# A change to a kernel

A Trainium2 kernel in raw Bass. Each change is traced through the code before it is run; then its result is given, and at the end why.

## The inputs

From the reference program:

~~~python
D_MODEL = 2048
BATCH = 1
SEQ = 256
DEPTH = 1
N_HEADS = 16
QK_NOPE_DIM = 128
QK_ROPE_DIM = 64
V_HEAD_DIM = 128
Q_LORA_RANK = 768
KV_LORA_RANK = 512
CONV_CHANNELS = D_MODEL
CONV_WIDTH = 31
CONV_PAD = CONV_WIDTH // 2
D_FF = 5632
ROPE_THETA = 10000.0
NORM_EPS = 1e-6
Q_BLOCK = 128
POS_OFFSET_MAX = 1024
COLS_CONV = 2 * CONV_CHANNELS
COLS_QDOWN = Q_LORA_RANK
COLS_KVDOWN = KV_LORA_RANK
COLS_KROPE = QK_ROPE_DIM
COLS_GATE_CONV = D_MODEL
COLS_GATE_MLA = D_MODEL
IN_COLS = COLS_CONV + COLS_QDOWN + COLS_KVDOWN + COLS_KROPE + COLS_GATE_CONV + COLS_GATE_MLA
IN_SPLITS = list(np.cumsum([COLS_CONV, COLS_QDOWN, COLS_KVDOWN, COLS_KROPE, COLS_GATE_CONV]).tolist())
kernel_name = "hybrid_conformer_mla_gated_encoder"
~~~

The reference program's inputs, by name, type and shape:

~~~text
x: float32 [1, 256, 2048]
positions: int32 [1, 256]
ffn1_norm_g: float32 [1, 2048]
ffn1_w_gate: float32 [1, 2048, 5632]
ffn1_w_up: float32 [1, 2048, 5632]
ffn1_w_down: float32 [1, 5632, 2048]
mix_norm_g: float32 [1, 2048]
w_in: float32 [1, 2048, 9536]
conv_w_dw: float32 [1, 31, 2048]
conv_b_dw: float32 [1, 2048]
conv_ln_g: float32 [1, 2048]
conv_ln_b: float32 [1, 2048]
conv_w_pw_out: float32 [1, 2048, 2048]
mla_q_norm_g: float32 [1, 768]
mla_w_uq: float32 [1, 768, 3072]
mla_kv_norm_g: float32 [1, 512]
mla_w_ukv: float32 [1, 512, 4096]
mla_w_o: float32 [1, 2048, 2048]
w_out: float32 [1, 2048, 2048]
ffn2_norm_g: float32 [1, 2048]
ffn2_w_gate: float32 [1, 2048, 5632]
ffn2_w_up: float32 [1, 2048, 5632]
ffn2_w_down: float32 [1, 5632, 2048]
final_norm_g: float32 [2048]
~~~

## The kernel

This version passes the check below. Parts that the changes do not touch are left out, as marked.

~~~python
from contextlib import ExitStack
import numpy as np
import concourse.bass as bass
from concourse import mybir
F32 = mybir.dt.float32
F32R = mybir.dt.float32r
I32 = mybir.dt.int32
ALU = mybir.AluOpType
ACT = mybir.ActivationFunctionType
AX = mybir.AxisListType
P = 128
T = 256
D = 2048
KT = D // P
# ... lines 15 to 17 left out
PAIRS = N_HEADS // 2
# ... lines 19 to 21 left out
KVT = KV_RANK // P
# ... lines 23 to 27 left out
EPS = 1e-6
WIDE = 512
DEEP = 2
SLOTS = 4
UNIT = WIDE * DEEP
AHEAD = SLOTS
# ... lines 34 to 38 left out
        self.kind, self.stage, self.i, self.width, self.deep, self.u0 = kind, stage, i, width, deep, u0
        self.n = deep // DEEP
        self.last = u0 + self.n - 1
        self.pair = 0
        self.act_before = 0
        self.dve_before = 0
# ... lines 45 to 54 left out
class Plan:
    def __init__(self):
        self.groups, self.turns, self.units = [], [], []
# ... lines 58 to 98 left out
        self.ends = {g.last: n for n, g in enumerate(self.groups)}
# ... lines 100 to 107 left out
    def add(self, kind, stage, i, width, deep):
        g = Group(kind, stage, i, width, deep, self.u)
        g.act_before, g.dve_before = self.acts, self.dves
# ... lines 111 to 129 left out
    def stage(self, name):
        return [g for g in self.groups if g.stage == name]
    def at(self, name):
        return self.stage(name)[0].u0
def encoder(nc, streams, xt_in, x_in, pos_in, gains_in, final_in, taps_in, const_in, freq_in, out):
    plan = Plan()
    groups, turns, units = plan.groups, plan.turns, plan.units
    n_units = len(units)
    H0 = plan.heads
    M0 = plan.at("mla_out")
    with ExitStack() as ctx:
        def sb(name, shape, dt=F32, stack=ctx):
            return stack.enter_context(nc.sbuf_tensor(name, shape, dt))
        def sem(name):
            return ctx.enter_context(nc.semaphore(name))
        raw = sb("raw", [P, SLOTS, UNIT])
        w_hi = sb("w_hi", [P, SLOTS, UNIT], F32R)
        w_lo = sb("w_lo", [P, SLOTS, UNIT], F32R)
        x = sb("x", [P, 2, D])
        h = sb("h", [P, KT, 2, T], F32R)
        identity = sb("identity", [P, P])
        gains = sb("gains", [P, 5 * KT + QT + KVT, 1])
        taps = sb("taps", [P, KT, TAPS + 1])
        pos_i = sb("pos_i", [P, 2], I32)
        pos_f = sb("pos_f", [P, 2])
        freq = sb("freq", [P, 2, ROPE])
        trig = sb("trig", [P, 2, 2, ROPE])
        sums = sb("sums", [P, 8, 2, 4])
# ... lines 158 to 163 stand in the diff
        rstd_ln = sb("rstd_ln", [P, 2])
        neg_mean = sb("neg_mean", [P, 2])
        row_max = sb("row_max", [P, 2, 2])
        row_sum = sb("row_sum", [P, 2, 2])
# ... lines 168 to 173 left out
        angle = sb("angle", [P, 2, 2, ROPE], F32, outs)
        laps = sb("laps", [P, 2, 2, ROPE], F32, outs)
        outs.close()
        prod = sb("prod", [P, 2, WIDE])
# ... lines 178 to 184 stand in the diff
        outs.close()
        outs = ExitStack()
        x0_squares = sb("x0_squares", [P, 2, D], F32, outs)
        sb("before_xt", [P, FT * 2 * T - KT * T - 2 * D], F32, outs)
        xt = sb("xt", [P, KT, T], F32, outs)
        outs.close()
        padded = sb("padded", [P, KT, T + 2 * PAD])
# ... lines 192 to 194 left out
        attn = sb("attn", [P, KT, 2, T], F32R, outs)
# ... lines 196 to 210 left out
        sig_mla = sb("sig_mla", [P, 2, D])
        outs = ExitStack()
        conv_tok = sb("conv_tok", [P, 2, D], F32, outs)
# ... lines 214 to 221 left out
        at = 0
        for name, n in (("ffn1", KT), ("mix", KT), ("ffn2", KT), ("ln_g", KT), ("ln_b", KT), ("q", QT), ("kv", KVT)):
            gain[name] = gains[:, at:at + n, :]
            at += n
        bank = [ctx.enter_context(nc.psum_tensor(f"bank{n}", [P, WIDE], F32)) for n in range(6)]
# ... lines 227 to 232 stand in the diff
        x_loaded = sem("x_loaded")
        small_loaded = sem("small_loaded")
        final_loaded = sem("final_loaded")
        hi_ready = sem("hi_ready")
        lo_ready = sem("lo_ready")
        unit_used = sem("unit_used")
        by_act = sem("by_act")
        by_dve = sem("by_dve")
# ... lines 241 to 244 left out
        squared = sem("squared")
        var_ready = sem("var_ready")
        root_ready = sem("root_ready")
        factor_ready = sem("factor_ready")
# ... lines 249 to 251 left out
        table_loaded = sem("table_loaded")
        xt_hi = sem("xt_hi")
        xt_lo = sem("xt_lo")
# ... lines 255 to 275 left out
        mean_ready = sem("mean_ready")
        ln_squared = sem("ln_squared")
        ln_scaled = sem("ln_scaled")
        ln_hi = sem("ln_hi")
# ... lines 280 to 285 stand in the diff
        def banks(g):
            return bank[2 * g.pair], bank[2 * g.pair + 1]
        def columns_of(g):
            return slice(WIDE * g.i, WIDE * (g.i + 1))
        def freed(g):
            return (by_act, g.act_before + 2) if g.kind in ON_ACT else (by_dve, g.dve_before + 2)
# ... lines 292 to 294 left out
        STAT = {"x0": 1, "mix": 2, "kv": 3, "q": 4, "ln": 5, "ffn2": 6, "final": 7}
        SQUARED = {"mix": 8, "kv": 10, "q": 12, "ffn2": 20, "final": 28}
        NEXT_STAT = {"ffn1_down": "mix", "w_out": "ffn2", "ffn2_down": "final"}
        FACTOR_OF = {"ffn1_up": "x0", "conv_in": "mix", "ffn2_up": "ffn2"}
        NEXT_GAIN = {"ffn1_down": "mix", "w_out": "ffn2"}
        FACTOR = {"ffn1_down": 0.5, "w_out": 1.0, "ffn2_down": 0.5}
        KV_END, Q_END = plan.stage("latents")[0].last, plan.stage("latents")[2].last
# ... lines 302 to 307 stand in the diff
        def taps_due(u):
            n = int(0.85 * max(0, min(u, QR0) - CONV0)) + max(0, u - H0 - 4)
            open_groups = sum(u >= g.last + 7 for g in plan.stage("conv_in") if g.kind == "glu")
            return min(n, TAPS * open_groups, N_TAPS)
# ... lines 312 to 319 left out
        @block.sync
        def _(sp):
            def load(u):
                stage, at, n = units[u]
# ... lines 324 to 336 stand in the diff
            sp.dma_start(pos_i[:, :], pos_in).then_inc(small_loaded, 16)
            for u in range(KT // DEEP, n_units):
                if u == plan.at("ffn2_up") + 8:
# ... lines 340 to 351 stand in the diff
                n = units[u][2]
                j = u % SLOTS
                act.wait_ge(raw_loaded[j], 16 * (u // SLOTS + 1))
                if u >= SLOTS:
                    act.wait_ge(unit_used, u + 1 - SLOTS)
                act.activation(w_hi[:, j, 0:n], raw[:, j, 0:n], ACT.Copy).then_inc(hi_ready, 1)
            def take_root(name):
                act.wait_ge(var_ready, STAT[name])
                act.activation(root[:, :], var[:, :], ACT.Sqrt).then_inc(root_ready, 1)
            squares = [0]
            def square(src, dst, acc, kept=1):
                if squares[0] > kept:
                    act.wait_ge(squared, squares[0] - kept)
                squares[0] += 1
                act.activation(dst, src, ACT.Square, accum_out=acc).then_inc(squared, 1)
            def finish(n):
                g = groups[n]
                cols = columns_of(g)
                if g.kind in ("gate", "glu_gate"):
                    func = ACT.Silu if g.kind == "gate" else ACT.Sigmoid
                    act.wait_ge(unit_used, g.last + 1)
                    act.wait_ge(by_dve, g.dve_before)
                    act.wait_ge(factor_ready, STAT[FACTOR_OF[g.stage]])
                    if squares[0]:
                        act.wait_ge(squared, squares[0])
                    for tt in range(2):
                        act.activation(opened[:, tt, :], banks(g)[tt][:, :], func,
                                       scale=rstd[:, tt:tt + 1]).then_inc(by_act, 1)
                elif g.kind in ("sig_conv", "sig_mla"):
                    dst = sig_conv if g.kind == "sig_conv" else sig_mla
                    act.wait_ge(unit_used, g.last + 1)
                    act.wait_ge(factor_ready, STAT["mix"])
                    if g.kind == "sig_mla":
                        act.wait_ge(turned, plan.k_turn + 1)
                    for tt in range(2):
                        act.activation(dst[:, tt, cols], banks(g)[tt][:, :], ACT.Sigmoid,
                                       scale=rstd[:, tt:tt + 1]).then_inc(by_act, 1)
                elif g.kind in ("resid", "final"):
                    stat = STAT[NEXT_STAT[g.stage]]
                    for tt in range(2):
                        act.wait_ge(by_dve, g.dve_before + tt + 1)
                        square(x[:, tt, cols], opened[:, tt, :], sums[:, stat, tt, g.i:g.i + 1])
                elif g.kind == "kv":
                    for tt in range(2):
                        act.wait_ge(by_dve, g.dve_before + tt + 1)
                        square(prod[:, tt, :], opened[:, tt, :], sums[:, STAT["kv"], tt, 0:1])
                elif g.kind == "q1":
                    for tt in range(2):
                        act.wait_ge(by_dve, g.dve_before + tt + 1)
                        square(cq_raw[:, tt, :], conv_squares[:, 0:Q_RANK], sums[:, STAT["q"], tt, 0:1], 0)
            def take_turns(n):
                g = groups[n]
                for b in range(g.turns):
# ... lines 405 to 411 left out
                    elif g.kind in ("resid", "kv", "q1"):
                        dst, col = {"kv": (c_kv, "kv"), "q1": (c_q, "q"), "resid": (h, NEXT_GAIN.get(g.stage))}[g.kind]
                        for r in range(2):
                            act.activation(dst[:, k + r, 0, :], pair[:, r, :], ACT.Copy,
                                           scale=gain[col][:, k + r, :]).then_inc(turn_hi, 1)
# ... lines 417 to 420 left out
            def take_late_turns():
                act.wait_ge(turned, plan.q_turn + 1)
                for r in range(2):
                    act.activation(c_q[:, 4 + r, 0, :], turned_bank[plan.q_turn % 2][:, r * T:(r + 1) * T], ACT.Copy,
                                   scale=gain["q"][:, 4 + r, :]).then_inc(turn_hi, 1)
# ... lines 426 to 431 left out
            def make_tap(n):
# ... lines 433 to 450 left out
                for r in range(4):
                    m = 4 * i + r
                    act.activation(conv_prod[made % 2][:, r, :], padded[:, m, t:t + T], ACT.Copy,
                                   scale=taps[:, m, t:t + 1]).then_inc(tap_made, 1)
# ... lines 455 to 461 left out
            def attend_scale(p):
                for j in range(2):
                    act.wait_ge(inv_ready, 2 * p + j + 1)
                    for q in range(2):
                        cols = slice(q * T, (q + 1) * T)
                        act.activation(probs[:, j, cols], probs[:, j, cols], ACT.Copy,
                                       scale=row_inv[:, j, q:q + 1]).then_inc(probs_ready, 1)
            def attend_turn(p):
                for j in range(2):
                    n = plan.probs_turn + 2 * p + j
                    act.wait_ge(turned, n + 1)
                    act.activation(probs_t[:, j, :], turned_bank[n % 2][:, :], ACT.Copy).then_inc(turn_hi, 1)
            def attend_out(p):
# ... lines 475 to 477 left out
                for j in range(2):
                    act.activation(attn[:, 2 * p + j, 0, :], out_bank[:, j * T:(j + 1) * T], ACT.Copy).then_inc(head_hi, 1)
            def keep_keys(s):
                act.wait_ge(unit_used, H0 + 4 * s + 3)
                if s:
                    act.wait_ge(scores_ready, 2 * s)
                act.activation(k_nope[:, :, :].rearrange("p j t -> p (j t)"), k_bank[:, :], ACT.Copy).then_inc(k_copied, 1)
            def keep_values(s):
                act.wait_ge(unit_used, H0 + 4 * s + 4)
                if s > 1:
                    act.wait_ge(value_summed, s - 1)
                act.activation(value[:, s % 2, :, :].rearrange("p k d -> p (k d)"), v_bank[:, :],
                               ACT.Copy).then_inc(v_copied, 1)
            def fore(n):
# ... lines 492 to 494 left out
                act.activation(conv_tok[:, tt, WIDE * i:WIDE * (i + 1)], turned_bank[t % 2][:, :], ACT.Copy,
                               accum_out=sums[:, 0, tt, i:i + 1]).then_inc(turn_hi, 1)
            def deviate(i):
                if i:
                    act.wait_ge(ln_squared, 2 * i)
                for tt in range(2):
                    act.activation(opened[:, tt, :], conv_tok[:, tt, WIDE * i:WIDE * (i + 1)], ACT.Square,
                                   bias=neg_mean[:, tt:tt + 1],
                                   accum_out=sums[:, STAT["ln"], tt, i:i + 1]).then_inc(ln_squared, 1)
            def back(n):
                t = plan.back_turn + n
                act.wait_ge(turned, t + 1)
                if n > 1:
                    act.wait_ge(ln_lo, n - 1)
                for r in range(2):
                    k = 2 * n + r
# ... lines 511 to 547 stand in the diff
                    attend_scale(s - 1)
                if (s == PAIRS + 1 and part == 0) or (2 <= s <= PAIRS and part == 1):
                    attend_out(s - 2)
                if part == 2 and 0 <= s < PAIRS:
                    keep_keys(s)
# ... lines 553 to 556 left out
                if FORE <= u - AHEAD < FORE + 8:
                    fore(u - AHEAD - FORE)
                if u == FORE + AHEAD + 9:
                    act.wait_ge(mean_ready, 1)
                    deviate(0)
                    deviate(1)
                if u == FORE + AHEAD + 10:
                    deviate(2)
                    deviate(3)
                if u == FORE + AHEAD + 11:
# ... lines 567 to 579 stand in the diff
                fixed_hi, fixed_lo = fixed
                moving_hi, moving_lo = moving
                pe.matmul(dst, fixed_hi, moving_hi, start=first, stop=False)
                pe.matmul(dst, fixed_hi, moving_lo, start=False, stop=False)
                return pe.matmul(dst, fixed_lo, moving_hi, start=False, stop=last)
            def turn(n, src, first_column):
                if n > 1:
                    pe.wait_ge(*turn_freed(n - 2))
                for r in range(2):
                    for tt in range(2):
                        c = first_column + r * P
                        last = pe.transpose(turned_bank[n % 2][:, r * T + tt * P:r * T + (tt + 1) * P],
                                            src[:, tt, c:c + P], identity[:, :])
                last.then_inc(turned, 1)
            def turn_group(n):
                g = groups[n]
                if n == 1:
                    pe.wait_ge(small_loaded, 64)
                if g.kind in ("up", "glu", "resid"):
                    pe.wait_ge(by_dve, g.dve_before + 2)
# ... lines 600 to 611 left out
            def late_turns():
# ... lines 613 to 617 left out
                for tt in range(2):
                    last = pe.transpose(turned_bank[n % 2][:, tt * P:(tt + 1) * P],
                                        k_rot[:, tt, :, :].rearrange("p d c -> p (d c)"), identity[:, :])
                last.then_inc(turned, 1)
# ... lines 622 to 628 left out
            def wait_banks(n):
# ... lines 630 to 639 left out
                elif n > 2:
                    pe.wait_ge(*freed(groups[n - 3]))
            def wait_stationary(g, k):
                if g.stage == "ffn1_up":
                    pe.wait_ge(xt_lo, k + 2)
                elif g.stage in ("ffn1_down", "ffn2_down"):
                    pe.wait_ge(turn_lo, low_turned(g.stage[:4] + "_up", ("up",), k))
                elif g.stage == "conv_in":
                    pe.wait_ge(turn_lo, low_turned("ffn1_down", ("resid",), k))
                elif g.stage == "q_rope":
                    t = turns[plan.q_turn]
                    pe.wait_ge(turn_lo, t.lo_before + t.lo)
                elif g.stage == "mla_out":
                    pe.wait_ge(head_lo, k + 2)
                elif g.stage == "conv_out":
                    pe.wait_ge(ln_lo, k // 2 + 1)
                elif g.stage == "w_out":
                    pe.wait_ge(turn_lo, low_turned("conv_out", ("merge",), k))
                elif g.stage == "ffn2_up":
                    pe.wait_ge(turn_lo, low_turned("w_out", ("resid",), k))
# ... lines 660 to 676 stand in the diff
                g = plan.stage("q_rope")[p // 4]
                pe.wait_ge(turn_hi, turns[g.turn + p % 4 // 2].hi_before + 1)
                if p:
                    pe.wait_ge(exp_ready, 4 * p)
                else:
                    pe.wait_ge(*freed(groups[plan.first_mla - 3]))
                for j in range(2):
                    for q in range(2):
                        cols = slice(q * P, (q + 1) * P)
                        dst = scores[j][:, q * T:(q + 1) * T]
                        pe.matmul(dst, q_nope[:, j, cols], k_nope[:, j, :], start=True, stop=False)
                        last = pe.matmul(dst, q_rope[:, p, 0, cols], k_rope[:, j, :], start=False, stop=True)
                    last.then_inc(scores_ready, 1)
            def attend_turn(p):
                for j in range(2):
# ... lines 692 to 694 left out
                    for q in range(2):
                        for k in range(2):
                            last = pe.transpose(turned_bank[n % 2][:, k * T + q * P:k * T + (q + 1) * P],
                                                probs[:, j, q * T + k * P:q * T + (k + 1) * P], identity[:, :])
                    last.then_inc(turned, 1)
            def attend_values(p):
# ... lines 701 to 704 left out
                else:
                    pe.wait_ge(*freed(groups[plan.first_mla - 1]))
                t = turns[plan.probs_turn + 2 * p + 1]
                pe.wait_ge(turn_hi, t.hi_before + 1)
                for j in range(2):
                    for k in range(2):
                        last = pe.matmul(out_bank[:, j * T:(j + 1) * T], value[:, p % 2, k, j * P:(j + 1) * P],
                                         probs_t[:, j, k * T:(k + 1) * T], start=(k == 0), stop=(k == 1))
                last.then_inc(value_summed, 1)
            def block_of(u, k):
                cols = slice(k * P, (k + 1) * P)
                return w_hi[:, u % SLOTS, cols], w_lo[:, u % SLOTS, cols]
            def head_pair(s):
# ... lines 718 to 720 left out
                pe.wait_ge(q_copied, s) if s else pe.wait_ge(*freed(groups[plan.first_mla - 2]))
                for j in range(2):
                    pe.wait_ge(lo_ready, u + j + 1)
                    for k in range(QT):
                        last = multiply(q_bank[:, j * T:(j + 1) * T], block_of(u + j, k),
                                        (c_q[:, k, 0, :], c_q[:, k, 1, :]), k == 0, k == QT - 1)
                    last.then_inc(unit_used, 1)
# ... lines 728 to 731 left out
                pe.wait_ge(lo_ready, u + 3)
                pe.wait_ge(k_copied, s) if s else pe.wait_ge(*freed(groups[plan.first_mla - 2]))
                for j in range(2):
                    for k in range(KVT):
                        last = multiply(k_bank[:, j * T:(j + 1) * T], block_of(u + 2, KVT * j + k),
                                        (c_kv[:, k, 0, :], c_kv[:, k, 1, :]), k == 0, k == KVT - 1)
                last.then_inc(unit_used, 1)
                pe.wait_ge(lo_ready, u + 4)
                pe.wait_ge(v_copied, s) if s else pe.wait_ge(*freed(groups[plan.first_mla - 1]))
                slot = (u + 3) % SLOTS
                for tt in range(2):
                    tokens = slice(tt * P, (tt + 1) * P)
                    for k in range(KVT):
                        cols = slice(2 * P * k, 2 * P * (k + 1))
                        last = multiply(v_bank[:, tt * T:(tt + 1) * T], (c_kv[:, k, 0, tokens], c_kv[:, k, 1, tokens]),
                                        (w_hi[:, slot, cols], w_lo[:, slot, cols]), k == 0, k == KVT - 1)
                last.then_inc(unit_used, 1)
# ... lines 749 to 753 left out
            def fore(n):
# ... lines 755 to 758 left out
                for r in range(4):
                    last = pe.transpose(turned_bank[t % 2][:, r * P:(r + 1) * P],
                                        conv[:, 4 * i + r, tt * P:(tt + 1) * P], identity[:, :])
                last.then_inc(turned, 1)
            def back(n):
# ... lines 764 to 770 stand in the diff
                    continue
                if u == M0:
                    attend_scores(PAIRS - 1)
                if u in plan.starts:
                    wait_banks(plan.starts[u])
                    g = groups[plan.starts[u]]
                wide_unit(u, g)
                turn_after(u)
                if u == Q_END + LATE_TURN_AFTER:
# ... lines 780 to 784 left out
                if u == M0 + 4:
                    attend_values(PAIRS - 1)
                if FORE <= u < FORE + 8:
                    fore(u - FORE)
# ... lines 789 to 794 stand in the diff
            def linked(ins):
                st[0] += 1
                ins.then_inc(stat_step, 1)
                dve.wait_ge(stat_step, st[0])
            def split_unit(u):
                n, j = units[u][2], u % SLOTS
                dve.wait_ge(hi_ready, u + 1)
                dve.tensor_tensor(w_lo[:, j, 0:n], raw[:, j, 0:n], w_hi[:, j, 0:n], ALU.subtract).then_inc(lo_ready, 1)
            def variance(name, parts, dim):
                stat = STAT[name]
                if name == "x0":
                    dve.wait_ge(x0_squared, 2)
                elif name == "ln":
                    dve.wait_ge(ln_squared, 8)
                else:
                    dve.wait_ge(squared, SQUARED[name])
                src = sums[:, stat, :, 0]
                if parts > 1:
                    linked(dve.tensor_reduce(total[:, :], sums[:, stat, :, 0:parts], AX.X, ALU.add))
                    src = total[:, :]
                dve.tensor_scalar(var[:, :], src, 1.0 / dim, EPS, ALU.mult, ALU.add).then_inc(var_ready, 1)
            def factor(name, dst):
                n = STAT[name]
                dve.wait_ge(var_ready, n)
                dve.wait_ge(root_ready, n)
                linked(dve.reciprocal(dst[:, :], root[:, :]))
                linked(dve.tensor_tensor(root[:, :], dst[:, :], dst[:, :], ALU.mult))
                linked(dve.tensor_tensor(root[:, :], root[:, :], var[:, :], ALU.mult))
                linked(dve.tensor_scalar(root[:, :], root[:, :], -0.5, 1.5, ALU.mult, ALU.add))
                dve.tensor_tensor(dst[:, :], dst[:, :], root[:, :], ALU.mult).then_inc(factor_ready, 1)
                dve.wait_ge(factor_ready, n)
# ... lines 826 to 830 left out
            def finish(n):
# ... lines 832 to 834 left out
                b, cols = banks(g), columns_of(g)
                dve.wait_ge(unit_used, g.last + 1)
                if g.kind in ("up", "glu"):
                    prod_free(g)
                    dve.wait_ge(by_act, groups[n - 1].act_before + 2)
                    for tt in range(2):
                        dve.scalar_tensor_tensor(out=prod[:, tt, :], in0=b[tt][:, :], scalar=rstd[:, tt:tt + 1],
                                                 in1=opened[:, tt, :], op0=ALU.mult, op1=ALU.mult).then_inc(by_dve, 1)
                elif g.kind in ("resid", "final"):
                    if g.stage == "ffn1_down" and g.i == 0:
                        dve.wait_ge(x_loaded, 64)
# ... lines 846 to 962 left out
            def take_tap(n):
# ... lines 964 to 975 left out
                for r in range(4):
                    m = 4 * i + r
                    dve.scalar_tensor_tensor(out=conv_acc[:, r, :], in0=padded[:, m, t:t + T], scalar=taps[:, m, t:t + 1],
                                             in1=conv_acc[:, r, :], op0=ALU.mult, op1=ALU.add).then_inc(tap_done, 1)
            def attend_max(p):
                for j in range(2):
# ... lines 982 to 985 left out
                    dve.tensor_scalar(row_max[:, j, :], row_inv[:, j, :], -SOFTMAX_SCALE, None,
                                      ALU.mult).then_inc(max_ready, 1)
            def attend_inv(p):
                for j in range(2):
                    dve.wait_ge(exp_ready, 4 * p + 2 * j + 2)
                    dve.reciprocal(row_inv[:, j, :], row_sum[:, j, :]).then_inc(inv_ready, 1)
            def keep_queries(s):
                dve.wait_ge(unit_used, H0 + 4 * s + 2)
                if s:
                    dve.wait_ge(scores_ready, 2 * s)
                dve.tensor_scalar(q_nope[:, :, :].rearrange("p j t -> p (j t)"), q_bank[:, :], 1.0, None,
                                  ALU.mult).then_inc(q_copied, 1)
            def split_heads(p):
                dve.wait_ge(head_hi, 2 * p + 2)
                for j in range(2):
                    dve.tensor_tensor(attn[:, 2 * p + j, 1, :], out_bank[:, j * T:(j + 1) * T], attn[:, 2 * p + j, 0, :],
                                      ALU.subtract).then_inc(head_lo, 1)
            def mean_of_channels():
                last = turns[plan.fore_turn + 7]
                dve.wait_ge(turn_hi, last.hi_before + 1)
                linked(dve.tensor_reduce(total[:, :], sums[:, 0, :, :], AX.X, ALU.add))
                dve.tensor_scalar(neg_mean[:, :], total[:, :], -1.0 / D, None, ALU.mult).then_inc(mean_ready, 1)
            def scale_channels():
                dve.wait_ge(mean_ready, 1)
                for i in range(4):
                    for tt in range(2):
                        part = conv_tok[:, tt, WIDE * i:WIDE * (i + 1)]
                        dve.tensor_scalar(part, part, neg_mean[:, tt:tt + 1], rstd_ln[:, tt:tt + 1], ALU.add,
                                          ALU.mult).then_inc(ln_scaled, 1)
            def split_channels(n):
# ... lines 1016 to 1018 left out
                dve.tensor_scalar(h[:, 2 * n:2 * n + 2, 0, :], two, 1.0, None, ALU.mult).then_inc(ln_hi, 1)
                dve.wait_ge(ln_hi, n + 1)
                dve.tensor_tensor(h[:, 2 * n:2 * n + 2, 1, :], two, h[:, 2 * n:2 * n + 2, 0, :],
                                  ALU.subtract).then_inc(ln_lo, 1)
            dve.memset(total[:, :], 0.0).then_inc(table_input, 1)
            dve.wait_ge(gains_loaded, 16)
            for u in range(n_units):
                s, part = (u - H0) // 4 - 1, (u - H0) % 4
                if u < KT // DEEP:
                    for k in range(DEEP * u, DEEP * (u + 1)):
# ... lines 1029 to 1046 stand in the diff
                if u == D1 + 46:
                    reduced_angles()
                if u == MIX_END + 3:
                    clear_once()
                for name, end, parts, dim, dst in (("mix", MIX_END, 4, D, rstd), ("kv", KV_END, 1, KV_RANK, rstd_kv),
                                                   ("q", Q_END, 1, Q_RANK, rstd_q), ("ffn2", FFN2_END, 4, D, rstd)):
                    if u == end + AHEAD:
                        variance(name, parts, dim)
                    if u == end + AHEAD + 1:
                        factor(name, dst)
                if u == KV_END + AHEAD + 1:
                    for tt in range(2):
                        dve.tensor_scalar(prod[:, tt, :], prod[:, tt, :], rstd_kv[:, tt:tt + 1], None,
                                          ALU.mult).then_inc(scaled, 1)
                if u == Q_END + AHEAD:
                    rotate_keys()
                if u == Q_END + AHEAD + 1:
                    for tt in range(2):
                        dve.tensor_scalar(cq_raw[:, tt, :], cq_raw[:, tt, :], rstd_q[:, tt:tt + 1], None,
                                          ALU.mult).then_inc(scaled, 1)
# ... lines 1067 to 1074 left out
                if u == FORE + AHEAD + 8:
                    mean_of_channels()
                if u == FORE + AHEAD + 11:
                    variance("ln", 4, D)
                if u == FORE + AHEAD + 12:
                    factor("ln", rstd_ln)
                    scale_channels()
                if BACK <= u - AHEAD < BACK + 8:
                    split_channels(u - AHEAD - BACK)
                for g in plan.stage("ffn2_down")[:3]:
                    if u == g.last + 8:
                        dve.wait_ge(final_loaded, 16)
                        dve.wait_ge(squared, SQUARED["ffn2"] + 2 * (g.i + 1))
                        for tt in range(2):
# ... lines 1089 to 1104 stand in the diff
def column_groups(*weights):
    cuts = range(0, weights[0].shape[1], WIDE)
    return np.concatenate([units_of(w[:, c:c + WIDE]) for c in cuts for w in weights], 0)
def padded_to(units, n):
    out = np.zeros(units.shape[:2] + (n,), units.dtype)
    out[:, :, :units.shape[2]] = units
    return out
def head_units(w_uq, w_ukv):
    q = w_uq.reshape(QT, P, PAIRS, 2, HEAD_DIM)[..., :P]
    kv = w_ukv.reshape(KVT, P, PAIRS, 2, 2 * P)
# ... lines 1115 to 1117 left out
    out[:, 2] = kv[..., :P].transpose(2, 1, 3, 0, 4).reshape(PAIRS, P, 2 * KVT * P)
    out[:, 3] = kv[..., P:].transpose(2, 1, 0, 3, 4).reshape(PAIRS, P, 2 * KVT * P)
# ... lines 1120 to 1122 left out
def kernel(**inputs):
# ... lines 1124 to 1150 left out
    tokens = a["x"][0]
# ... lines 1152 to 1179 left out
~~~

## The check

Each version is built for the chip and then run in the instruction-level simulator with its race detector on. The run must end, and the outputs must be finite and agree with the reference within bounds. A version can fail by a data race, a semaphore race, a deadlock, NaN or inf, wrong values, a read of memory that it has not written, or a refusal by the build. The simulator fills memory that was never written with NaN and refuses most reads of bytes that still belong to an earlier tile. The race detector takes semaphore waits and drains, with what follows from them, as order. Queue order serves between TensorE's matmuls and transposes, except in the row-tile case below; on another engine it does not order a compute instruction's write after an earlier compute instruction's read, whatever the distance. It also counts as data races, when nothing orders them, two engines on one PSUM bank and 32-partition quadrant, reads included; two matmuls from different row tiles of one tiling mode into one bank and quadrant; and two Pool instructions in which different Q7 cores both read or both write the same 16 partitions, the cores being counted from each operand's start partition. A wait on an engine's compute instruction covers its earlier compute instructions. Most reads of SBUF or PSUM bytes last written under another tensor's name are refused, padding included.

## Change 1, to the kernel above

~~~diff
--- before.py
+++ after.py
@@ -158,6 +158,7 @@
         total = sb("total", [P, 2])
         var = sb("var", [P, 2])
         root = sb("root", [P, 2])
+        table = sb("table", [P, 2])
         rstd = sb("rstd", [P, 2])
         rstd_kv = sb("rstd_kv", [P, 2])
         rstd_q = sb("rstd_q", [P, 2])
@@ -178,7 +179,7 @@
         opened = sb("opened", [P, 2, WIDE])
         conv_squares = opened[:, :, :].rearrange("p a b -> p (a b)")
         active = prod[:, :, :].rearrange("p a (b t) -> p (a b) t", b=2)
-        sb("before_hidden", [P, 248])
+        sb("before_hidden", [P, 246])
         outs = ExitStack()
         hidden = sb("hidden", [P, FT, 2, T], F32R, outs)
         final_gain = sb("final_gain", [P, D], F32, outs)
@@ -227,6 +228,9 @@
         turned_bank = [ctx.enter_context(nc.psum_tensor(f"turned{n}", [P, WIDE], F32)) for n in range(2)]
         q_bank, k_bank, v_bank, out_bank = bank[0], bank[1], bank[2], bank[3]
         scores = bank[4:6]
+        first_loaded = sem("first_loaded")
+        first_hi = sem("first_hi")
+        first_lo = sem("first_lo")
         raw_loaded = [sem(f"raw_loaded{j}") for j in range(SLOTS)]
         xt_loaded = [sem(f"xt_loaded{j}") for j in range(KT // DEEP)]
         gains_loaded = sem("gains_loaded")
@@ -280,6 +284,7 @@
         ln_lo = sem("ln_lo")
         merge_ready = sem("merge_ready")
         gained = sem("gained")
+        first_tile_done = sem("first_tile_done")
         out_by_dve = sem("out_by_dve")
         out_by_act = sem("out_by_act")
         stored = sem("stored")
@@ -302,6 +307,10 @@
         MIX_END = plan.stage("ffn1_down")[-1].last
         FFN2_END = plan.stage("w_out")[-1].last
         D1 = plan.at("ffn1_down")
+        TAIL = n_units - SLOTS
+        HALF = D // 2
+        BY_DVE = 1216
+        X0_AT, OPEN_AT = 12, 16
         FORE, BACK = M0 + 6, M0 + 21
         CONV0, QR0 = plan.at("conv_in") + 22, plan.at("q_rope")
         N_TAPS = 4 * TAPS
@@ -324,13 +333,17 @@
                 if u >= SLOTS:
                     sp.wait_ge(lo_ready, u + 1 - SLOTS)
                 sp.dma_start(raw[:, u % SLOTS, 0:n], streams[stage][at, :, 0:n]).then_inc(raw_loaded[u % SLOTS], 16)
+            def load_xt(u):
+                k = slice(DEEP * u, DEEP * (u + 1))
+                sp.dma_start(xt[:, k, :], xt_in[:, k, :]).then_inc(xt_loaded[u], 16)
+            stage, at, n = units[0]
+            sp.dma_start(raw[:, 0, 0:WIDE], streams[stage][at, :, 0:WIDE]).then_inc(first_loaded, 16)
+            load_xt(0)
             sp.dma_start(gains[:, :, :], gains_in).then_inc(gains_loaded, 16)
-            for u in range(KT // DEEP):
-                sp.dma_start(xt[:, DEEP * u:DEEP * (u + 1), :], xt_in[:, DEEP * u:DEEP * (u + 1), :]).then_inc(xt_loaded[u], 16)
+            sp.dma_start(raw[:, 0, WIDE:n], streams[stage][at, :, WIDE:n]).then_inc(raw_loaded[0], 16)
+            for u in range(1, KT // DEEP):
+                load_xt(u)
                 load(u)
-                if u >= 4:
-                    cols = slice(WIDE * (u - 4), WIDE * (u - 3))
-                    sp.dma_start(x[:, :, cols], x_in[:, :, cols]).then_inc(x_loaded, 16)
             sp.dma_start(identity[:, :], const_in).then_inc(small_loaded, 16)
             sp.dma_start(taps[:, :, :], taps_in).then_inc(small_loaded, 16)
             sp.dma_start(freq[:, :, :], freq_in).then_inc(small_loaded, 16)
@@ -340,12 +353,18 @@
                     sp.wait_ge(unit_used, plan.at("ffn2_up"))
                     sp.dma_start(final_gain[:, :], final_in).then_inc(final_loaded, 16)
                 load(u)
-            for n in range(4):
-                sp.wait_ge(out_by_dve, n + 1)
-                sp.wait_ge(out_by_act, n + 1)
-                cols = slice(WIDE * n, WIDE * (n + 1))
-                sp.dma_start(out[:, :, cols], x[:, :, cols]).then_inc(stored, 16)
-            sp.wait_ge(stored, 64)
+                if X0_AT - 4 <= u < X0_AT:
+                    cols = slice(WIDE * (u - X0_AT + 4), WIDE * (u - X0_AT + 5))
+                    sp.dma_start(x[:, :, cols], x_in[:, :, cols]).then_inc(x_loaded, 16)
+            sp.wait_ge(out_by_dve, 1)
+            sp.dma_start(out[:, 0, 0:HALF], x[:, 0, 0:HALF]).then_inc(stored, 16)
+            sp.wait_ge(out_by_act, 1)
+            sp.dma_start(out[:, 0, HALF:D], x[:, 0, HALF:D]).then_inc(stored, 16)
+            for n in range(2):
+                cols = slice(BY_DVE // 2 * n, BY_DVE // 2 * (n + 1))
+                sp.wait_ge(out_by_dve, n + 2)
+                sp.dma_start(out[:, 1, cols], x[:, 1, cols]).then_inc(stored, 16)
+            sp.wait_ge(stored, 80)
         @block.scalar
         def _(act):
             def round_unit(u):
@@ -511,37 +530,46 @@
                     act.activation(active[:, k % 4, :], turned_bank[t % 2][:, r * T:(r + 1) * T], ACT.Silu,
                                    scale=gain["ln_g"][:, k, :], bias=gain["ln_b"][:, k, :]).then_inc(turn_hi, 1)
             act.wait_ge(table_input, 1)
-            act.activation(root[:, :], total[:, :], ACT.Copy).then_inc(table_loaded, 1)
-            act.wait_ge(gains_loaded, 16)
+            act.activation(table[:, :], total[:, :], ACT.Copy).then_inc(table_loaded, 1)
             for u in range(n_units):
                 s, part = (u - H0) // 4 - 1, (u - H0) % 4
                 if part == 0 and 1 <= s <= PAIRS:
                     attend_exp(s - 1)
+                if u == 0:
+                    act.wait_ge(first_loaded, 16)
+                    act.activation(w_hi[:, 0, 0:WIDE], raw[:, 0, 0:WIDE], ACT.Copy).then_inc(first_hi, 1)
+                    act.wait_ge(gains_loaded, 16)
                 if u < KT // DEEP:
                     act.wait_ge(xt_loaded[u], 16)
                     for k in range(DEEP * u, DEEP * (u + 1)):
                         act.activation(h[:, k, 0, :], xt[:, k, :], ACT.Copy, scale=gain["ffn1"][:, k, :]).then_inc(xt_hi, 1)
-                round_unit(u)
-                if u - AHEAD + 1 in plan.ends:
+                if u == 0:
+                    act.wait_ge(raw_loaded[0], 16)
+                    act.activation(w_hi[:, 0, WIDE:UNIT], raw[:, 0, WIDE:UNIT], ACT.Copy).then_inc(hi_ready, 1)
+                else:
+                    round_unit(u)
+                if u == OPEN_AT:
+                    finish(0)
+                elif u - AHEAD + 1 in plan.ends and plan.ends[u - AHEAD + 1]:
                     finish(plan.ends[u - AHEAD + 1])
                 if u - AHEAD in plan.turn_at:
                     take_turns(plan.turn_at[u - AHEAD])
                 if u - AHEAD == Q_END + LATE_TURN_AFTER:
                     take_late_turns()
-                if u == 9:
-                    take_root("x0")
-                if u in (7, 8):
+                if u in (X0_AT, X0_AT + 1):
                     act.wait_ge(x_loaded, 64)
-                    tt = u - 7
+                    tt = u - X0_AT
                     act.activation(x0_squares[:, tt, :], x[:, tt, :], ACT.Square,
                                    accum_out=sums[:, STAT["x0"], tt, 0:1]).then_inc(x0_squared, 1)
+                if u == X0_AT + 2:
+                    take_root("x0")
+                for name, end in (("mix", MIX_END), ("kv", KV_END), ("q", Q_END), ("ffn2", FFN2_END)):
+                    if u == end + AHEAD:
+                        take_root(name)
                 if u == D1 + 60:
                     act.wait_ge(angle_ready, 1)
                     act.activation(trig[:, :, :, :].rearrange("p a b c -> p (a b c)"),
                                    trig[:, :, :, :].rearrange("p a b c -> p (a b c)"), ACT.Sin).then_inc(trig_ready, 1)
-                for name, end in (("mix", MIX_END), ("kv", KV_END), ("q", Q_END), ("ffn2", FFN2_END)):
-                    if u == end + AHEAD:
-                        take_root(name)
                 for n in range(taps_due(u), taps_due(u + 1)):
                     make_tap(n)
                 if part == 0 and 1 <= s <= PAIRS:
@@ -567,13 +595,22 @@
                     take_root("ln")
                 if BACK <= u - AHEAD < BACK + 8:
                     back(u - AHEAD - BACK)
-            finish(plan.ends[n_units - 1])
-            take_root("final")
-            act.wait_ge(factor_ready, STAT["final"])
-            act.wait_ge(gained, 8)
-            for n in range(4):
-                act.activation(x[:, 1, WIDE * n:WIDE * (n + 1)], x[:, 1, WIDE * n:WIDE * (n + 1)], ACT.Copy,
-                               scale=rstd[:, 1:2]).then_inc(out_by_act, 1)
+                if u == n_units - SLOTS:
+                    act.wait_ge(table_loaded, 1)
+                    act.wait_ge(small_loaded, 64)
+                    act.activation(table[:, :], identity[:, 0:2], ACT.Sqrt).then_inc(table_loaded, 1)
+            g = groups[-1]
+            for tt in range(2):
+                act.wait_ge(by_dve, g.dve_before + tt + 1)
+                square(x[:, tt, columns_of(g)], opened[:, tt, :], sums[:, STAT["final"], tt, g.i:g.i + 1])
+                act.wait_ge(var_ready, STAT["final"] + tt)
+                act.activation(root[:, tt:tt + 1], var[:, tt:tt + 1], ACT.Sqrt).then_inc(root_ready, 1)
+                act.wait_ge(factor_ready, STAT["final"] + tt)
+                act.wait_ge(gained, 7 + tt)
+                cols = slice((HALF, BY_DVE)[tt], D)
+                act.activation(x[:, tt, cols], x[:, tt, cols], ACT.Copy, scale=rstd[:, tt:tt + 1]).then_inc(out_by_act, 1)
+            act.wait_ge(out_by_act, 2)
+            act.dma_start(out[:, 1, BY_DVE:D], x[:, 1, BY_DVE:D]).then_inc(stored, 16)
         @block.tensor
         def _(pe):
             def multiply(dst, fixed, moving, first, last):
@@ -660,17 +697,37 @@
             def wide_unit(u, g):
                 fixed = STATIONARY[g.stage]
                 slot, w = u % SLOTS, g.width
-                pe.wait_ge(lo_ready, u + 1)
-                if g is plan.stage(g.stage)[0]:
-                    wait_stationary(g, DEEP * (u - g.u0))
+                if u:
+                    pe.wait_ge(lo_ready, u + 1)
+                    if g is plan.stage(g.stage)[0]:
+                        wait_stationary(g, DEEP * (u - g.u0))
                 for r in range(DEEP):
                     k = DEEP * (u - g.u0) + r
+                    if u == 0:
+                        pe.wait_ge(first_lo if r == 0 else lo_ready, 1)
+                        pe.wait_ge(xt_lo, r + 1)
                     moving = w_hi[:, slot, r * w:(r + 1) * w], w_lo[:, slot, r * w:(r + 1) * w]
                     for tt in range(2):
                         tokens = slice(tt * P, (tt + 1) * P)
                         last = multiply(banks(g)[tt][:, 0:w], (fixed[:, k, 0, tokens], fixed[:, k, 1, tokens]), moving,
                                         k == 0, k == g.deep - 1)
                 last.then_inc(unit_used, 1)
+            def last_units():
+                g = groups[-1]
+                for tt in range(2):
+                    tokens = slice(tt * P, (tt + 1) * P)
+                    for u in range(TAIL, n_units):
+                        if tt == 0:
+                            pe.wait_ge(lo_ready, u + 1)
+                        for r in range(DEEP):
+                            k = DEEP * (u - g.u0) + r
+                            cols = slice(r * WIDE, (r + 1) * WIDE)
+                            last = multiply(banks(g)[tt][:, :], (hidden[:, k, 0, tokens], hidden[:, k, 1, tokens]),
+                                            (w_hi[:, u % SLOTS, cols], w_lo[:, u % SLOTS, cols]), False, k == g.deep - 1)
+                        if tt == 1:
+                            last.then_inc(unit_used, 1)
+                    if tt == 0:
+                        last.then_inc(first_tile_done, 1)
             def attend_scores(p):
                 pe.wait_ge(q_copied, p + 1)
                 pe.wait_ge(k_copied, p + 1)
@@ -764,7 +821,7 @@
                 pe.wait_ge(ln_scaled, 2 * (n // 2 + 1))
                 turn(plan.back_turn + n, conv_tok, 2 * P * n)
             u = 0
-            while u < n_units:
+            while u < TAIL:
                 if H0 <= u < M0:
                     head_pair((u - H0) // 4)
                     u += 4
@@ -789,6 +846,7 @@
                 if BACK <= u < BACK + 8:
                     back(u - BACK)
                 u += 1
+            last_units()
         @block.vector
         def _(dve):
             st = [0]
@@ -1029,18 +1087,27 @@
                         dve.wait_ge(xt_hi, k + 1)
                         dve.scalar_tensor_tensor(out=h[:, k, 1, :], in0=xt[:, k, :], scalar=gain["ffn1"][:, k, :],
                                                  in1=h[:, k, 0, :], op0=ALU.mult, op1=ALU.subtract).then_inc(xt_lo, 1)
+                        if k == 0:
+                            dve.wait_ge(first_hi, 1)
+                            dve.tensor_tensor(w_lo[:, 0, 0:WIDE], raw[:, 0, 0:WIDE], w_hi[:, 0, 0:WIDE],
+                                              ALU.subtract).then_inc(first_lo, 1)
                 if part == 0 and 1 <= s <= PAIRS:
                     attend_max(s - 1)
-                split_unit(u)
+                if u == 0:
+                    dve.wait_ge(hi_ready, 1)
+                    dve.tensor_tensor(w_lo[:, 0, WIDE:UNIT], raw[:, 0, WIDE:UNIT], w_hi[:, 0, WIDE:UNIT],
+                                      ALU.subtract).then_inc(lo_ready, 1)
+                else:
+                    split_unit(u)
                 if u - AHEAD + 1 in plan.ends:
                     finish(plan.ends[u - AHEAD + 1])
                 if u - AHEAD in plan.turn_at:
                     take_turns(plan.turn_at[u - AHEAD])
                 if u - AHEAD == Q_END + LATE_TURN_AFTER:
                     take_late_turns()
-                if u == 8:
+                if u == X0_AT + 2:
                     variance("x0", 1, D)
-                if u == 9:
+                if u == X0_AT + 3:
                     factor("x0", rstd)
                 if u == D1 + 40:
                     laps_of_angles()
@@ -1089,16 +1156,27 @@
                             part_of_x = x[:, tt, columns_of(g)]
                             dve.tensor_tensor(part_of_x, part_of_x, final_gain[:, columns_of(g)], ALU.mult).then_inc(gained, 1)
             g = groups[-1]
-            finish(plan.ends[n_units - 1])
-            variance("final", 4, D)
             for tt in range(2):
+                n = STAT["final"] + tt
+                one = slice(tt, tt + 1)
+                dve.wait_ge(*((first_tile_done, 1), (unit_used, n_units))[tt])
                 part_of_x = x[:, tt, columns_of(g)]
+                dve.scalar_tensor_tensor(out=part_of_x, in0=banks(g)[tt][:, :], scalar=FACTOR[g.stage], in1=part_of_x,
+                                         op0=ALU.mult, op1=ALU.add).then_inc(by_dve, 1)
+                dve.wait_ge(squared, SQUARED["final"] - 1 + tt)
+                linked(dve.tensor_reduce(total[:, one], sums[:, STAT["final"], tt, :], AX.X, ALU.add))
+                dve.tensor_scalar(var[:, one], total[:, one], 1.0 / D, EPS, ALU.mult, ALU.add).then_inc(var_ready, 1)
                 dve.tensor_tensor(part_of_x, part_of_x, final_gain[:, columns_of(g)], ALU.mult).then_inc(gained, 1)
-            factor("final", rstd)
-            dve.wait_ge(gained, 8)
-            for n in range(4):
-                part_of_x = x[:, 0, WIDE * n:WIDE * (n + 1)]
-                dve.tensor_scalar(part_of_x, part_of_x, rstd[:, 0:1], None, ALU.mult).then_inc(out_by_dve, 1)
+                dve.wait_ge(root_ready, n)
+                linked(dve.reciprocal(rstd[:, one], root[:, one]))
+                linked(dve.tensor_tensor(root[:, one], rstd[:, one], rstd[:, one], ALU.mult))
+                linked(dve.tensor_tensor(root[:, one], root[:, one], var[:, one], ALU.mult))
+                linked(dve.tensor_scalar(root[:, one], root[:, one], -0.5, 1.5, ALU.mult, ALU.add))
+                dve.tensor_tensor(rstd[:, one], rstd[:, one], root[:, one], ALU.mult).then_inc(factor_ready, 1)
+                dve.wait_ge(factor_ready, n)
+                dve.wait_ge(gained, 7 + tt)
+                for cols in ((slice(0, HALF),), (slice(0, BY_DVE // 2), slice(BY_DVE // 2, BY_DVE)))[tt]:
+                    dve.tensor_scalar(x[:, tt, cols], x[:, tt, cols], rstd[:, one], None, ALU.mult).then_inc(out_by_dve, 1)
 def units_of(w):
     k, width = w.shape
     return w.reshape(k // (DEEP * P), DEEP, P, width).transpose(0, 2, 1, 3).reshape(-1, P, DEEP * width)
~~~

### Trace

1. Hunks in order.
 - `table` [P,2] is added and `before_hidden` drops from 248 to 246.
 - New semaphores: `first_loaded`, `first_hi`, `first_lo`, `first_tile_done`. New constants: `TAIL`, `HALF`, `BY_DVE`, `X0_AT`, `OPEN_AT`.
 - SP: unit 0 is loaded in halves, `load_xt` interleaves, `x` loads move to u = 8..11, and stores become four on SP plus one on ACT.
 - ACT: the early Copy goes to `table`, unit 0 is rounded in halves, `finish(0)` moves to u = 16, x0 squares to 12 and 13, the root to 14. A Sqrt goes to `table` at n_units-4, and the final section runs per `tt`.
 - PE: `wide_unit` gets u = 0 waits, and `last_units` replaces the last four units.
 - DVE: the split of unit 0 is halved, x0 statistics move to 14 and 15, and the final section runs per `tt`.

2. Space. `table` adds 8 bytes per partition ahead of the overlay and the filler loses 8, so the data bytes balance; any padding effect is small. Nothing reads `table`.

3. Does unit 0 start correctly? SP fills `raw[:, 0, 0:WIDE]` on `first_loaded`, and `raw[:, 0, WIDE:n]` on `raw_loaded[0]`, which reaches 16. ACT waits 16 on each before its half. Unit 4 then expects 16*(4//4+1) = 32, and `load(4)` adds the second 16. ACT reads `gain["ffn1"]` only after `act.wait_ge(gains_loaded, 16)`, now inside u = 0. DVE waits `first_hi` 1, writes the first `w_lo` half, waits `hi_ready` 1, writes the second and increments `lo_ready` to 1. All 1024 columns get written. SP's `load(4)` waits `lo_ready` 1, which follows both DVE halves, and those follow both ACT reads. So the overwrite of raw slot 0 is ordered.

4. Can SP stall there? At u = 4..7 it waits `lo_ready` 1..4. Those need `xt_loaded[0..3]`, gains and raw 0..3, all issued earlier on SP. It advances.

5. PE at u = 0: r = 0 waits `first_lo` 1 and `xt_lo` 1. The former covers `w_hi` through `first_hi`, the latter `h[:, 0]` through `xt_hi`. r = 1 waits `lo_ready` 1 and `xt_lo` 2. At u = 1, `wait_stationary` asks `xt_lo` for k + 2 = 4, as needed for k = 2 and 3.

6. Moved `x` and x0 statistics. SP issues the four `x` slices after `load(8)`..`load(11)`; `load(11)` needs `lo_ready` 8. ACT at u = 12 waits `x_loaded` 64, which can be met without ACT's unit 12. Squares come at 12 and 13; DVE at 14 waits `x0_squared` 2 and raises `var_ready` 1. ACT at 14 does the root, after its own `hi_ready` for 14. DVE at 15 raises `factor_ready` 1. ACT's `finish(0)` at 16 waits for it. No cycle appears.

7. Does the late `finish(0)` collide with anything? `plan.ends[7]` is 0, so the `elif` skips u = 10, and u = 16 looks up 13, which is no end: with 8 units per ffn1_up group the ends are 7, 15, 23. DVE closes group 1 at u = 18 and waits `by_act` 2, given at ACT's 16. PE reuses the pair at group 3, unit 24, after `freed(groups[0])`. ACT at 16 needs only PE progress to about unit 13. All can proceed.

8. Question: does a later `x0_squares` write strike `hidden`? It covers the first 4096 floats, `hidden` k = 0..7. The first `hidden` tiles come from group 1's turns, which need PE `turned`, itself behind `by_dve` from group 1's DVE finish at u = 18. DVE had waited `x0_squared` 2 at 14. So those writes come after by semaphores. `xt` lies at the far end: `before_xt` is 22528 - 4096 - 4096 floats.

9. `root` versus `table`: the early Copy no longer touches `root`, whose first writer is now `take_root("x0")`, before `reciprocal` reads it. The second `table` write waits `table_loaded` 1, and the `identity` read waits `small_loaded` 64, the sum of four DMAs of 16. The values under Sqrt are 0 and 1.

10. Tail of PE. The main loop stops at `TAIL`, and the last group has 22 units (44 tiles deep), so its first 18 have run with `start` at k = 0. `last_units` runs tile 0 over the last four, then tile 1; k ends at 2*21 + 1 = 43, which stops both. The moving data of four units occupy four different slots. Does ACT wait for a release that tile 1 has yet to give? The last `round_unit` waits `unit_used` n_units - 4, exactly `TAIL`. The hang closes there. DVE's `split_unit` needs only `hi_ready`.

11. PSUM: DVE reads `banks(g)[0]` after `first_tile_done`, placed on the last tile 0 matmul, while PE writes `banks(g)[1]`, another bank by `bank[2 * g.pair], bank[2 * g.pair + 1]`. The Trainium skill's PSUM page makes collisions a matter of bank and quadrant, so this overlap is clean. PE issues no `start=True` into either bank after the split, so accumulation bits survive.

12. Final counts. The earlier value of `squared` is 26; ACT's two squares make 27 and 28, and DVE waits 28 - 1 + tt = 27, 28. `var_ready`, `root_ready` and `factor_ready` were 6, and both sides use 7 and 8. `gained` was 6 from three groups, then 7 and 8. ACT tile 0 waits `by_dve` dve_before + 1 and DVE gives it before waiting `squared`; DVE's tile 1 wait on `unit_used` follows all tile 0 work. No circular wait.

13. Data order in the final section. The gain multiply overwrites `part_of_x` after `squared` 27, which covers ACT's read and, through `by_dve`, DVE's own earlier write. `total` is passed through `linked`; `var` returns through `root_ready`. Writing `rstd[:, one]` follows ACT's older reads by `squared`; DVE's older reads are covered through `by_dve` and ACT's reply.

14. Columns: tile 0 is 0:1024 by DVE and 1024:2048 by ACT; tile 1 is 0:608, 608:1216 by DVE and 1216:2048 by ACT. Each scale waits `gained` 7 + tt, covering the groups' multiplies. Stores follow `out_by_dve` 1, 2, 3 and `out_by_act` 1, 2. ACT's DMA waits for its own copy to complete. The DMA page allows ACT as an issuer, and five stores give 80, the sum SP waits for.

15. Same-engine writes to `opened`: the last squares use `kept=1`, so all but the immediately preceding square, which wrote the other half, have completed.

16. Weighing: no fault survives. The riskiest new access is DVE's read of the tile 0 bank while PE still accumulates tile 1; `dve.wait_ge(*((first_tile_done, 1), (unit_used, n_units))[tt])` closes it. Remaining doubt lies in left-out lines, such as padding and unseen waits. The forecast is a pass.

Verdict before the run: it passes the check (chance of passing: 90 in 100).

### Result

The version passed the check.

## Why change 1 passed

A near version read memory that it had not written, or went out of bounds:

~~~text
RuntimeError: Attempt to read data for sbuf tensor x0_squares (id: 40) accessed memory that's potentially conflicting with
  - hidden (line 142, 
~~~

From that version to this one:

~~~diff
--- before.py
+++ after.py
@@ -603,5 +603,5 @@
             for tt in range(2):
                 act.wait_ge(by_dve, g.dve_before + tt + 1)
-                square(x0_squares[:, tt, 0:WIDE], x[:, tt, columns_of(g)], sums[:, STAT["final"], tt, g.i:g.i + 1])
+                square(x[:, tt, columns_of(g)], opened[:, tt, :], sums[:, STAT["final"], tt, g.i:g.i + 1])
                 act.wait_ge(var_ready, STAT["final"] + tt)
                 act.activation(root[:, tt:tt + 1], var[:, tt:tt + 1], ACT.Sqrt).then_inc(root_ready, 1)
~~~

The easiest place to break is the hand-written final square on ACT. `square(src, dst, acc, kept=1)` takes the source first, and its body `act.activation(dst, src, ACT.Square, accum_out=acc)` reverses the order.

This version passes `x[:, tt, columns_of(g)]` as source and `opened[:, tt, :]` as destination. The source was written under its own name by DVE's `scalar_tensor_tensor`, and `act.wait_ge(by_dve, g.dve_before + tt + 1)` orders the read after it. DVE multiplies that slice by the gain only after `squared` reaches 27 or 28.

The near version passed `x0_squares[:, tt, 0:WIDE]` as source and the `x` slice as destination. `x0_squares` starts where `hidden` starts, and `hidden` was written there after the early x0 squares. The message names exactly this: a read for `x0_squares` on memory conflicting with `hidden`. It does not name the instruction; the final square is the likely one, as only that line differs. The rule, that most reads of bytes last written under another name are refused, comes from the check and the message. Beyond the refusal (not run), squares of `hidden` values would have replaced `x` and fed the statistic.

On a chip. No chip run of this version is shown, and a pass in the simulator leaves that open.

The trace in hindsight. The steps that bear on the decision are 8 (`x0_squares` lies over `hidden` k = 0..7), 13 (order of the `x` slice) and 15 (`opened` free to be overwritten). None asked which argument of `square` is the source, the very point of the near version; step 16 ranked the PSUM read highest instead. Step 7 rested on left-out lines for group kinds and `ON_ACT`, step 8 for the writes of `hidden`, step 9 for the contents of `const_in`. The pass settles the doubt about padding and unseen waits for the simulator.

To carry over. When a statistic's square is written out by hand through a helper, match each argument to source or destination in the helper's signature, and check that the source's bytes were last written under that name, above all where a scratch buffer overlays a later tensor.
